# A change to a kernel

A Trainium2 kernel in raw Bass. Each change is traced through the code before it is run; then its result is given, and at the end why.

## The inputs

From the reference program:

~~~python
D_MODEL = 1024
BATCH = 1
SEQ = 512
DEPTH = 1
MEM_LEN = 256
RET_HEADS = 4
RET_HEAD_DIM = 128
RET_WIDTH = RET_HEADS * RET_HEAD_DIM
DIFF_HEADS = 4
DIFF_HALF_DIM = 64
DIFF_V_DIM = 2 * DIFF_HALF_DIM
DIFF_WIDTH = DIFF_HEADS * DIFF_V_DIM
MIX_WIDTH = RET_WIDTH + DIFF_WIDTH
IN_COLS = 4 * RET_WIDTH + 3 * DIFF_WIDTH
MEM_HEADS = 4
MEM_HEAD_DIM = D_MODEL // MEM_HEADS
D_FF = 2816
CHUNK = 128
Q_BLOCK = 128
EPS = 1e-6
NEG_BIG = -1e30
NEG_INF = -1e30
BIG = 1e30
NSA_HEADS = 16
NSA_GROUPS = 4
NSA_HPG = NSA_HEADS // NSA_GROUPS
NSA_DH = 64
NSA_SCALE = NSA_DH ** -0.5
CMP_BLOCK = 32
CMP_STRIDE = 16
CMP_HIDDEN = 128
SEL_BLOCK = 64
SEL_TOPK = 16
N_LOCAL_FORCED = 2
WINDOW = 512
SEL_QBLOCK = 32
WIN_QBLOCK = 128
ML_HEADS = 4
ML_DH = 128
ML_CHUNK = 64
CONV_WIDTH = 4
MEM_DH = 128
MEM_SCALE = MEM_DH ** -0.5
D_FF_2 = -(-8 * D_MODEL // (3 * 256)) * 256
N_BRANCH = 3
NSA_Q = NSA_HEADS * NSA_DH
NSA_KV = NSA_GROUPS * NSA_DH
ML_W = ML_HEADS * ML_DH
def setup_inputs(seed=0):
    out = dict(first_inputs(seed))
    for name, value in second_inputs(seed + 1).items():
        if name != "x":
            out[name + "_2"] = value
    return out
def setup_inputs(seed=0):
    import zlib
    import numpy as np
    out = dict(_drawn_inputs(seed))
    spreads = {}
    factors = {'norm_ffn1': 3.304,
     'ret_norm': 5.545,
     'diff_q_norm': 4.184,
     'diff_k_norm': 4.155,
     'diff_norm': 3.497,
     'norm_mem_q': 8.0,
     'norm_mem_kv': 8.0,
     'mem_q_norm': 8.0,
     'mem_k_norm': 8.0,
     'norm_ffn2': 6.054,
     'cmp_pe_k_2': 64.0,
     'ml_conv_b_2': 28.545,
     'g_mem_2': 5.377,
     'cmp_w1_k_2': 5.018,
     'cmp_w2_k_2': 5.064,
     'cmp_pe_v_2': 8.0,
     'ml_head_g_2': 8.0}
    for name, (base, spread) in spreads.items():
        noise = np.random.default_rng([zlib.crc32(name.encode()), seed]).standard_normal(out[name].shape)
        drawn = base * np.exp(spread * noise) if base else spread * noise
        out[name] = __import__('jax').numpy.asarray(drawn.astype(out[name].dtype))
    for name, factor in factors.items():
        out[name] = (out[name] * factor).astype(out[name].dtype)
    return out
~~~

## The kernel

This version passes the check below. Parts that the changes do not touch are left out, as marked.

~~~python
from contextlib import ExitStack, contextmanager
import numpy as np
import concourse.bass as bass
from concourse import mybir
F32 = mybir.dt.float32
F32R = mybir.dt.float32r
ACT = mybir.ActivationFunctionType
ALU = mybir.AluOpType
AX = mybir.AxisListType
P = 128
D = 1024
T = 512
M = 256
KD = D // P
TT = T // P
MT = M // P
FF = 2816
KF = FF // P
EPS = 1e-6
NEG = -1e30
HEADS = 4
CMP_L, CMP_S, CMP_N = 32, 16, 31
GATE_COLS = 56
GROUPS = 4
# ... lines 25 to 38 left out
K_ID, K_ONE, K_BLK = 0, 128, 256
K_BASE = 384
K_CAUS = 0
K_CAUST = 512
K_CUM = 1024
# ... lines 44 to 65 stand in the diff
KV1 = dict(products=16, pieces=2, free0=2, free1=2, free2=2, free3=2, free4=1, free5=1, free6=1, free7=1, sqs=1, rcp=1, rinv=1,
# ... lines 67 to 73 stand in the diff
NSA = dict(products=4, splits=4, highs=4, free0=1, free1=1, free2=1, free3=1 + NP, heads=1, twins=1,
           scores=8 + NJ, free4=4 + NP, free5=4 + NP, cmps=4, exps=4 + NJ,
           dve=20 + NJ, probs=4 + NJ, turned=4 + NJ, free6=4 + NP, outs=2, free7=2)
GATES = dict(outs=1, free7=1, gates=1, acts=5, free2=1, dve=4, stats=2, free3=2, turned=1, free6=1)
SPREAD = dict(scores=8, free4=4, free5=4)
ML = dict(products=4, splits=4, highs=4, free0=2, free1=1, free2=1, heads=1, dve=15, convs=2, exps=4, scores=4, free4=2,
          free5=2, outs=1, turned=1, free6=1, free7=1, sqs=1, stats=1, free3=1, rcp=1, rinv=1, cats=1)
MEM2 = dict(products=3, splits=1, highs=1, free0=1, free1=1, free2=1, scores=4, free4=2, free5=2, negmax=4, exps=4,
            dve=4, probs=4, turned=4, free6=4, outs=1, free7=1)
MERGE = dict(products=6, splits=3, highs=3, free0=3, free1=3, dve=2)
STREAM = [
    (KF // 2, FFN_UP, [8] * 4), (1, FFN_DOWN, [k for k in CHUNKS for _ in range(KD)]),
    (1, KV1, [8] * 16), (1, MIX, [8] * 36), (1, MEMA, [8] * 16),
    (KF // 2, FFN_UP, [8] * 4), (1, FFN_DOWN, [k for k in CHUNKS for _ in range(KD)]),
# ... lines 88 to 101 left out
    def at(self, name, more=0):
        value = self.base.get(name, 0) + more
        if self.turn is not None and self.events.get(name, 0):
            value = self.turn * self.events[name] + value
        return value
    def past(self, events, turns=1):
        for name, k in events.items():
            self.base[name] = self.base.get(name, 0) + k * turns
        for slot, k in slot_loads(events):
            self.base[f"loads{slot}"] = self.base.get(f"loads{slot}", 0) + k * turns
# ... lines 112 to 119 left out
def build(nc, xT, memT, mem2T, par, con, tab, headtab, w8, w7, w4, gatew, cmpw1, cmpw2, outT):
    with ExitStack() as ctx:
# ... lines 122 to 125 left out
        def sem(name):
            return ctx.enter_context(nc.semaphore(name))
        bank = [ctx.enter_context(nc.psum_tensor(f"bank{b}", [P, 512], F32)) for b in range(8)]
# ... lines 129 to 143 left out
        ssum = sb("ssum", T)
        var = sb("var", T)
        rinv = sb("rinv", T)
# ... lines 147 to 167 left out
        sq = sc
# ... lines 169 to 193 left out
        ident, ones, blocks64 = consts[:, K_ID:K_ID + P], consts[:, K_ONE:K_ONE + P], consts[:, K_BLK:K_BLK + P]
        negmax, esum = lanes[:, 0:2], lanes[:, 4:8]
        negmax4, maxs4, vsum = lanes[:, 0:4], lanes[:, 20:24], lanes[:, 24:40]
        ms, root_ms = hp[:, 0:8], hp[:, 8:16]
# ... lines 198 to 216 left out
        free = [sem(f"bank{b}_free") for b in range(8)]
        products = sem("panel_products")
        stats = sem("sums_over_partitions")
        scores = sem("scores_made")
        turned = sem("probs_turned")
        outs = sem("attention_out")
# ... lines 223 to 228 stand in the diff
        h32s = sem("h_tiles")
        hlos = sem("h_low_parts")
        xs = sem("x_tiles")
        negmaxs = sem("negated_maxima")
        probs = sem("probabilities")
        cmps = sem("shifted_compressed_scores")
        cats = sem("head_outputs")
# ... lines 236 to 238 left out
        rinvs = sem("inverse_rms")
        squares = sem("squares")
        sqs = sem("head_squares")
        hhis = sem("h_high_parts")
# ... lines 243 to 245 left out
        sums = sem("square_sums")
        cleared = sem("sum_cleared")
        highs = sem("panel_high_parts")
        splits = sem("panels_split")
# ... lines 250 to 253 left out
        def _(sp):
# ... lines 255 to 322 left out
            for k in range(KD):
                sp.wait_ge(xs, done + k + 1)
# ... lines 325 to 327 left out
        def _(pool):
# ... lines 329 to 332 left out
            def clear_sum(stat):
                pool.wait_ge(stats, n.at("stats", stat))
                pool.memset(ssum[:, :], 0.0).then_inc(cleared, 1)
            def add_square(k, parity, width=T):
                pool.wait_ge(squares, n.at("squares", k + 1))
                pool.wait_ge(sums, n.at("sums", k))
                pool.tensor_tensor(ssum[:, 0:width], ssum[:, 0:width], sq[:, parity, 0:width],
                                   ALU.add).then_inc(sums, 1)
# ... lines 341 to 347 stand in the diff
                    pool.wait_ge(loaded[j], 16 * n.at(f"loads{j}", load))
                    pool.wait_ge(products, n.at("products", product))
                w, (high, low) = slot[j][:, 0:kt, :], (parts[nth % 2][:, c, 0:kt, :] for c in range(2))
                if product != "act":
                    pool.tensor_tensor(high, w, nought.unsqueeze(2).to_broadcast([P, KD, P]), ALU.add).then_inc(highs, 1)
                pool.wait_ge(highs, n.at("highs", nth + 1))
                pool.tensor_tensor(low, w, high.bitcast(F32), ALU.subtract).then_inc(splits, 1)
# ... lines 355 to 360 left out
            def cleared_before_turns():
                clear_sum(0)
                n.past(CLEAR)
                pool.wait_ge(cleared, n.at("cleared"))
            def ffn(memory=False):
                if memory:
                    for j in range(4):
                        if j == 2:
                            sum_tiles(0, M)
                            n.past(SQUARES)
                        split(j, j, "act")
                    n.past(FFN_UP)
                split_turns(KF // 2 - memory, FFN_UP, range(4))
                if memory:
                    n.past(MEM_NORM)
                for q in range(DOWN):
                    if q == 2:
                        cleared_before_turns()
# ... lines 379 to 386 stand in the diff
                for q in range(KD):
# ... lines 388 to 398 stand in the diff
            n.past(KV1)
            for p in range(30):
                split(p, p % RING, "act" if 10 <= p < 28 else -KV1["products"] if p < 2 else p - 1, load=1 + p // RING)
            for a, k in enumerate(LATE[3:]):
                pool.wait_ge(hhis, n.at("hhis", LATE.index(k) + 1))
                pool.tensor_tensor(hlo[:, k, :], hid[:, k, :], hhi[:, k, :].bitcast(F32), ALU.subtract).then_inc(plows, 1)
            clear_sum(0)
            pool.wait_ge(cleared, n.at("cleared", 1))
# ... lines 407 to 414 stand in the diff
                split(p, p % RING, "act" if p >= 2 else p - 1, load=1 + p // RING)
            for a in range(3):
                pool.wait_ge(hhis, n.at("hhis", a + 4))
                pool.tensor_tensor(hlo[:, a + 3, :], hid[:, a + 3, :], hhi[:, a + 3, :].bitcast(F32),
                                   ALU.subtract).then_inc(plows, 1)
            clear_sum(0)
            pool.wait_ge(cleared, n.at("cleared", 1))
# ... lines 422 to 429 stand in the diff
            sum_tiles(1)
            n.past(RESCALE)
            n.past(NORM)
# ... lines 433 to 436 left out
            pool.wait_ge(free[3], n.at("free3"))
            pool.wait_ge(free[6], n.at("free6"))
            def group_gates(i):
                pool.wait_ge(outs, n.at("outs"))
                pool.wait_ge(probs, n.at("probs"))
# ... lines 442 to 458 left out
        def _(pe):
# ... lines 460 to 472 left out
            def h_panel(nth, out, stationary_tokens=False, ready=None, between=None, moving=(hhi, hlo),
# ... lines 474 to 476 left out
                pe.wait_ge(splits, n.at("splits", nth + 1))
# ... lines 478 to 486 left out
                else:
                    for k in range(kt):
                        if ready is not None:
                            pe.wait_ge(hhis, ready - kt + k + 1)
# ... lines 491 to 494 left out
                    for k in range(kt):
                        if ready is not None:
                            pe.wait_ge(hlos, ready - kt + k + 1)
                        mm = pe.matmul(out, high[:, k, :], mlo[:, k, :], start=False, stop=(stop and k == kt - 1))
                mm.then_inc(products, 1)
            def emptied(b, more=0):
                pe.wait_ge(free[b], n.at(f"free{b}", more))
            def stat(k, matrix, *sources):
                emptied(3, k)
                width = sources[0].shape[1]
                for a, s in enumerate(sources):
# ... lines 506 to 514 stand in the diff
                    n.past(SQUARES)
                with n.turns(pe, KF // 2, FFN_UP):
                    for u in range(2):
                        emptied(0, u)
                        h_panel(2 * u, bank[0][:, :], ready=h_done if u == 0 else None)
# ... lines 520 to 526 stand in the diff
                        if c == 0:
                            emptied(m)
                        h_panel(c * KD + m, bank[m][:, :], ready=None if m else n.at("hlos", sum(CHUNKS[:c + 1])),
                                moving=stores[c % 2], kt=k, start=(c == 0), stop=(c == len(CHUNKS) - 1))
                n.past(FFN_DOWN)
            def out_product(events):
                for m in range(KD):
                    if "xs" in events and m >= 2:
                        pe.wait_ge(xs, n.at("xs", m - 1))
                    elif "xs" in events:
# ... lines 537 to 547 left out
            def turn_probs(k, tile, source, p):
                pe.wait_ge(probs, n.at("probs", p))
                emptied(6, k)
                for b in range(tile):
                    mm = pe.transpose(bank[6][:, b * P:(b + 1) * P], source[:, b * P:(b + 1) * P], ident)
                mm.then_inc(turned, 1)
            def causal_out(out, values, start=True):
                for j in range(TT):
                    mm = pe.matmul(out[:, j * P:T], values(j), PT[:, j, j * P:T], start=(start and j == 0),
                                   stop=(start and j == TT - 1), skip_group_check=not start)
                return mm
            def turns_with_tails(turns, events, turn, tails):
                for none in (True, False):
                    with n.turns(pe, 1 if none else turns - 1, events):
                        turn([None] * len(tails) if none else tails)
# ... lines 563 to 569 stand in the diff
            def memory_pass(p):
                q, at = p % 4, 2 * (p // 4)
                pe.wait_ge(loaded[p % RING], 16 * n.at(f"loads{p % RING}", 2 + p // RING * 2))
                if p == 0:
                    pe.wait_ge(mems, n.at("mems"))
                for t in range(MT):
                    if q == 0:
                        emptied(at + t)
                    out = bank[at + t][:, :].rearrange("p (a c) -> p a c", a=4)
                    for j in range(2):
                        k = 2 * q + j
                        mm = pe.matmul(out, memh[:, k, t * P:(t + 1) * P], slot[p % RING][:, j::2, :],
                                       start=(q == 0 and j == 0), stop=(q == 3 and j == 1))
# ... lines 583 to 591 stand in the diff
            for h in range(HEADS):
                for c in range(2):
                    for t in range(MT):
                        mm = pe.transpose(bank[h][:, c * M + t * P:c * M + (t + 1) * P],
                                          km[:, 2 * (h // 2) + t, (2 * (h % 2) + c) * P:(2 * (h % 2) + c + 1) * P], ident)
            mm.then_inc(turned, 1)
            for p in range(12, 16):
                memory_pass(p)
            n.past(KV1)
            h_done = n.at("hlos")
            def values(p, banks, ready=None):
                q, (high, low) = p % 4, (parts[p % 2][:, c, :, :] for c in range(2))
                pe.wait_ge(splits, n.at("splits", p + 1))
                for t in range(TT):
# ... lines 606 to 609 left out
                    for j in range(2):
                        k = 2 * q + j
                        if ready is not None and t == 0:
                            pe.wait_ge(hhis, ready - KD + k + 1)
                        pe.matmul(out, hhi[:, k, tokens], high[:, j::2, :], start=(q == 0 and j == 0), stop=False)
                        pe.matmul(out, hhi[:, k, tokens], low[:, j::2, :], start=False, stop=False)
                for t in range(TT):
                    tokens = slice(t * P, (t + 1) * P)
                    out = bank[banks[t]][:, :].rearrange("p (h c) -> p h c", h=HEADS)
                    for j in range(2):
                        k = 2 * q + j
                        if ready is not None and t == 0:
                            pe.wait_ge(hlos, ready - KD + k + 1)
                        mm = pe.matmul(out, hlo[:, k, tokens], high[:, j::2, :], start=False, stop=(q == 3 and j == 1))
                mm.then_inc(products, 1)
            def dense(p, a, b):
                out, (high, low) = bank[(p - 8) % 3][:, :], (parts[p % 2][:, c, :, :] for c in range(2))
                if a == 0:
                    pe.wait_ge(splits, n.at("splits", p + 1))
                    if p >= 31:
                        pe.wait_ge(xs, n.at("xs", p - 30))
# ... lines 631 to 989 left out
            width = (GROUPS + 1) * CMP_N
# ... lines 991 to 1112 left out
            with n.turns(pe, HEADS, MEM2):
# ... lines 1114 to 1132 left out
                mm.then_inc(outs, 1)
            branches_done = (n.at("cats"), n.at("free7"))
            with n.turns(pe, KD, MERGE):
                for j, (k0, kt) in enumerate(((0, 8), (8, 4), (12, 4))):
# ... lines 1137 to 1139 left out
                    pe.wait_ge(cats, branches_done[0])
# ... lines 1141 to 1148 left out
            norm()
            n.past(ADD_Z_LAST)
        @block.scalar
        def _(act):
# ... lines 1153 to 1158 left out
            act.dma_start(gate_w[:, :, :], gatew).then_inc(cmp_loaded, 16)
            act.dma_start(w2[:, :], cmpw2).then_inc(cmp_loaded, 16)
            def square(k, parity, source, first=False):
                if not (first and k < 2):
                    act.wait_ge(sums, n.at("sums", k - 1))
                act.activation(sq[:, parity, 0:source.shape[1]], source, ACT.Square).then_inc(squares, 1)
# ... lines 1165 to 1170 stand in the diff
            def copy(out, source, b, scale=1.0):
                act.activation(out, source, ACT.Copy, scale=scale).then_inc(free[b], 1)
            def high_part(nth, j, product, load=1, kt=KD):
# ... lines 1174 to 1176 left out
                act.activation(parts[nth % 2][:, 0, 0:kt, :], slot[j][:, 0:kt, :], ACT.Copy).then_inc(highs, 1)
            def out_product(source, written, count, events, square_of):
# ... lines 1179 to 1181 left out
                for k in range(KD):
                    act.activation(hhi[:, k, :], source[:, k, :], ACT.Copy).then_inc(hhis, 1)
# ... lines 1184 to 1189 left out
            def x_square(k):
                act.wait_ge(xs, n.at("xs", k + 1))
                square(k, k % 2, x[:, k, :])
            def z_square(k):
                act.wait_ge(products, n.at("products", k + 1))
                square(k, k % 2, bank[k % 2][:, :])
                copy(hid[:, k, :], bank[k % 2][:, :], k % 2)
            def norm(ffn=False):
# ... lines 1198 to 1204 stand in the diff
                n.past(NORM)
            def ffn_up():
                for part in EARLY:
                    last = part == EARLY[-1]
                    with n.turns(act, part[0], FFN_UP):
                        for u in range(2):
# ... lines 1211 to 1215 left out
                            act.wait_ge(free[1], n.at("free1", u - 1) if u else n.at("free1"))
# ... lines 1217 to 1221 left out
                    act.wait_ge(free[1], n.at("free1"))
                    for k in part[1]:
                        act.activation(stores[0][0][:, k, :], hid[:, k, :], ACT.Copy).then_inc(hhis, 1)
# ... lines 1225 to 1227 left out
            def z_square_down(m):
                act.wait_ge(products, n.at("products", DOWN - KD + m + 1))
                square(m, m % 2, bank[m][:, :])
                copy(big8[:, m, :], bank[m][:, :], m)
            def ffn_down(square_of, memory=False):
                def hidden_highs(c, since=0, until=None):
                    k0 = sum(CHUNKS[:c])
                    for k in range(since, until or CHUNKS[c]):
                        act.activation(stores[c % 2][0][:, k, :], hid[:, k0 + k, :], ACT.Copy).then_inc(hhis, 1)
                high_part(0, 0, -1, kt=CHUNKS[0])
                high_part(1, 1, 0, kt=CHUNKS[0])
                n.past(CLEAR)
                for q in range(2, DOWN):
                    high_part(q, q % RING, q - 1, load=1 + q // RING, kt=CHUNKS[q // KD])
                    if q == 2 and memory:
                        root(0)
                        n.past(MEM_NORM)
                    if q == 3:
                        act.wait_ge(free[1], n.at("free1"))
                        hidden_highs(1, 0, 4)
                    if q == 4:
                        hidden_highs(1, 4)
# ... lines 1250 to 1253 left out
                    if q >= DOWN - 6:
                        square_of(q - DOWN + 6)
                for k in range(6, KD):
                    square_of(k)
                n.past(FFN_DOWN)
            def ffn_of_memory(loads):
# ... lines 1260 to 1262 left out
                n.past(SQUARES)
                ffn_up()
                ffn_down(x_square_down, memory=True)
            def exponential(k, width):
                act.wait_ge(negmaxs, n.at("negmax", k + 1))
                act.activation(ex[:, k % 3, 0:width], sc[:, k % 2, 0:width], ACT.Exp, bias=negmax[:, k % 2:k % 2 + 1],
                               accum_out=esum[:, k % 3:k % 3 + 1]).then_inc(exps, 1)
            def place_turned(k, i, blocks):
                act.wait_ge(turned, n.at("turned", k + 1))
                copy(PT[:, 0:blocks, i * P:(i + 1) * P],
                     bank[6][:, 0:blocks * P].rearrange("p (a b) -> p a b", a=blocks), 6)
# ... lines 1274 to 1280 stand in the diff
            for f in range(2):
                act.wait_ge(products, n.at("products", 4 * (f + 1)))
                for t in range(MT):
                    for a in range(2):
                        at = 4 * f + 2 * t + a
                        sq_of = act.activation(hid[:, at // 2, (at % 2) * M:(at % 2 + 1) * M], bank[2 * f + t][:, a * M:(a + 1) * M], ACT.Square,
                                               accum_out=ms[:, at:at + 1])
            sq_of.then_inc(sqs, 1)
            act.wait_ge(rcp, n.at("rcp", 1))
            act.activation(root_ms, ms, ACT.Sqrt).then_inc(rinvs, 1)
            act.wait_ge(rinvs, n.at("rinv", 1))
# ... lines 1292 to 1296 left out
            act.wait_ge(turned, n.at("turned", 1))
# ... lines 1298 to 1304 left out
            def head_squares(v, b, out, gain):
                if v >= 2:
                    act.wait_ge(stats, n.at("stats", v))
                act.activation(sqh[:, v % 2, :], bank[b][:, :], ACT.Square).then_inc(sqs, 1)
                copy(out, bank[b][:, :], b, gain)
            def head_root(v, w=1):
                act.wait_ge(rcp, n.at("rcp", v + 1))
                if w == 2:
                    act.activation(rinv[:, :].rearrange("p (a b) -> p a b", b=64),
                                   ms[:, 0:8].unsqueeze(2).to_broadcast([P, 8, 64]), ACT.Sqrt).then_inc(rinvs, 1)
                else:
                    act.activation(root_ms[:, 0:4], ms[:, 0:4], ACT.Sqrt).then_inc(rinvs, 1)
            def row_exponentials(i, row):
                act.wait_ge(negmaxs, n.at("negmax", 4 * i + row + 1))
                for m in range(2):
                    a, width = 2 * (row % 2) + m, (row + 1) * P
# ... lines 1321 to 1326 left out
            def high_tile(k):
                act.activation(hhi[:, k, :], hid[:, k, :], ACT.Copy).then_inc(hhis, 1)
# ... lines 1329 to 1409 left out
            def query_tiles(h):
                for c in range(2):
                    p = 2 * h + c
                    act.wait_ge(products, n.at("products", p + 1))
                    if c == 0 and h >= 1:
                        act.wait_ge(stats, n.at("stats", h))
# ... lines 1416 to 1428 left out
            def place_pair(h, pair):
                act.wait_ge(turned, n.at("turned", 2 * h + pair + 1))
                copy(PT[:, 2 * (h % 2):2 * (h % 2) + 2, pair * M:(pair + 1) * M],
                     bank[6][:, :].rearrange("p (j n) -> p j n", j=MT), 6)
            for h in range(HEADS):
# ... lines 1434 to 1437 left out
                if h >= 1:
                    for c in range(2):
                        act.wait_ge(outs, n.at("outs", 2 * h - 1 + c))
# ... lines 1441 to 1450 left out
            for c in range(2):
                act.wait_ge(outs, n.at("outs", 7 + c))
                act.activation(hhi[:, 6 + c, :], bank[(7, 2)[c]][:, :], ACT.Copy).then_inc(hhis, 1)
# ... lines 1454 to 1458 left out
                x_square(k)
            n.past(MEMA)
            norm(ffn=True)
# ... lines 1462 to 1468 stand in the diff
            n.past(RESCALE)
            norm()
            act.wait_ge(outs, n.at("outs", 1))
            copy(gate_rows, bank[7][0:GATE_COLS, :], 7)
# ... lines 1473 to 1486 left out
            act.wait_ge(free[3], n.at("free3", 1))
# ... lines 1488 to 1492 left out
            act.wait_ge(stats, n.at("stats", 1))
# ... lines 1494 to 1496 left out
            act.wait_ge(turned, n.at("turned", 1))
# ... lines 1498 to 1504 left out
            act.wait_ge(stats, n.at("stats", 2))
# ... lines 1506 to 1508 left out
            with n.turns(act, GROUPS, NSA) as i:
# ... lines 1510 to 1533 left out
                for p in range(NP + 2):
# ... lines 1535 to 1540 left out
                    if p < NP:
                        for k in (2 * p, 2 * p + 1):
                            b, width = 4 + k % 2, (p % 4 + 1) * P
# ... lines 1544 to 1560 left out
            with n.turns(act, HEADS, ML):
# ... lines 1562 to 1570 left out
                act.wait_ge(cats, n.at("cats"))
# ... lines 1572 to 1575 left out
                act.wait_ge(turned, n.at("turned", 1))
                act.activation(var[:, :], bank[6][:, :], ACT.Abs).then_inc(free[6], 1)
# ... lines 1578 to 1580 left out
            with n.turns(act, HEADS, MEM2) as i:
# ... lines 1582 to 1592 left out
                act.wait_ge(outs, n.at("outs", 1))
                copy(hid[:, bass.ds(i + 12, 1), :].rearrange("p a t -> p (a t)"), bank[7][:, :], 7)
            high_part(0, 0, -1)
            for last in (False, True):
                with n.turns(act, 1 if last else KD - 1, MERGE):
                    high_part(1, 2, -3)
                    for j in range(3):
# ... lines 1600 to 1602 left out
                            high_part(0, 0, 5, load=2)
                        act.wait_ge(products, n.at("products", 2 * j + 1))
                        act.wait_ge(free[1], n.at("free1", j) if j < 1 else n.at("free1", j - 1))
# ... lines 1606 to 1612 stand in the diff
            n.past(ADD_Z)
# ... lines 1614 to 1624 stand in the diff
                dve.wait_ge(free[3], n.at("free3", k + 1))
                dve.reciprocal(var[:, 0:width], var[:, 0:width]).then_inc(rcp, 1)
                dve.wait_ge(rinvs, n.at("rinv", r + 1))
            def scaled(out, source, gain, width=T):
                return dve.scalar_tensor_tensor(out, source, gain, rinv[:, 0:width], ALU.mult, ALU.mult)
            def apply_norm(g):
                for k in range(KD + 2):
                    if k < KD:
                        scaled(h32[:, k, :], x[:, k, :], params[:, g + k:g + k + 1]).then_inc(h32s, 1)
                    if k >= 2:
                        a = k - 2
# ... lines 1636 to 1643 stand in the diff
                return a[:, bass.ds(k, 1), :].rearrange("p a t -> p (a t)")
            def low_part(c, k):
                high, low = (store[:, k, :] for store in stores[c % 2])
                at = sum(CHUNKS[:c]) + k
                dve.wait_ge(hhis, n.at("hhis", at + 1))
                dve.tensor_tensor(low, hid[:, at, :], high.bitcast(F32), ALU.subtract).then_inc(hlos, 1)
            def ffn_up():
                done = 0
                for turns, early in EARLY:
                    with n.turns(dve, turns, FFN_UP) as i:
                        for u in range(2):
                            dve.wait_ge(free[0], n.at("free0", u + 1))
                            dve.wait_ge(products, n.at("products", 2 * u + 2))
                            dve.tensor_tensor(tile(hid, i * 2 + (2 * done + u)), silu[:, u, :], bank[1][:, :],
                                              ALU.mult).then_inc(free[1], 1)
# ... lines 1659 to 1667 left out
            def ffn_down(memory_gain=None, into_x=True):
# ... lines 1669 to 1674 left out
                if into_x:
                    for m in range(KD):
                        dve.wait_ge(products, n.at("products", DOWN - KD + m + 1))
                        dve.scalar_tensor_tensor(x[:, m, :], bank[m][:, :], 0.5, x[:, m, :],
                                                 ALU.mult, ALU.add).then_inc(free[m], 1)
                n.past(FFN_DOWN)
            def low_parts(source):
                for k in range(KD):
                    dve.wait_ge(hhis, n.at("hhis", k + 1))
                    dve.tensor_tensor(hlo[:, k, :], source[:, k, :], hhi[:, k, :].bitcast(F32),
                                      ALU.subtract).then_inc(hlos, 1)
            def out_x():
                n.past(CLEAR)
                low_parts(hid)
                for k in range(KD):
                    dve.wait_ge(products, n.at("products", k + 1))
                    dve.tensor_tensor(x[:, k, :], bank[k % 2][:, :], x[:, k, :], ALU.add).then_inc(xs, 1)
                n.past(OUT_X)
            def masked_scores(k, width, mask, b_more=0, s_more=0):
# ... lines 1694 to 1696 left out
                dve.tensor_tensor_reduce(sc[:, k % 2, 0:width], bank[b][:, 0:width], mask, 1.0, -3e38,
                                         ALU.add, ALU.max, maxs[:, k % 2:k % 2 + 1]).then_inc(free[b], 1)
                dve.wait_ge(free[b], n.at(f"free{b}", b_more + k // 2 + 1))
                dve.tensor_scalar(negmax[:, k % 2:k % 2 + 1], maxs[:, k % 2:k % 2 + 1], -1.0, None,
                                  ALU.mult).then_inc(negmaxs, 1)
            def normalise(k, width, gate=None, d_more=0, e_more=0, buffers=(ex[:, 0, :], ex[:, 1, :], ex[:, 2, :])):
# ... lines 1703 to 1705 left out
                dve.reciprocal(r, total).then_inc(dves, 1)
                dve.wait_ge(dves, n.at("dve", d_more + k + 1))
                e = buffers[k % len(buffers)][:, 0:width]
                if gate is None:
                    dve.tensor_scalar(e, e, r, None, ALU.mult).then_inc(probs, 1)
                else:
                    dve.tensor_scalar(e, e, r, gate, ALU.mult, ALU.mult).then_inc(probs, 1)
            no_mask = tables[:, K_CAUS:K_CAUS + M]
            for s in (*free, cats, xs):
                dve.sem_inc(s, 1)
# ... lines 1716 to 1722 stand in the diff
            ffn_down(G_MEMKV)
            norm(G_MIX)
            dve.tensor_tensor(gqk, params[:, C_MQ:C_MQ + 2], params[:, C_MK:C_MK + 2], ALU.mult).then_inc(dves, 1)
            dve.wait_ge(sqs, n.at("sqs", 1))
            dve.tensor_scalar(ms, ms, 1.0 / M, EPS, ALU.mult, ALU.add).then_inc(dves, 1)
            dve.wait_ge(dves, n.at("dve", 2))
            dve.reciprocal(ms, ms).then_inc(rcp, 1)
# ... lines 1730 to 1735 left out
            def inverse_mean(v, scale, eps, w=1):
                dve.wait_ge(stats, n.at("stats", 1 + v + 1))
                s = step(dve.tensor_scalar(ms[:, 0:4 * w], bank[3][:, 0:4 * w], scale, eps, ALU.mult, ALU.add))
                dve.wait_ge(dves, n.at("dve", s))
                dve.reciprocal(ms[:, 0:4 * w], ms[:, 0:4 * w]).then_inc(rcp, 1)
            def spread_scaled(v, tile, copied, count):
                dve.wait_ge(copied, count)
                dve.wait_ge(spreads, n.at("spreads", v + 1))
                dve.tensor_tensor(tile, tile, bank[3][:, :], ALU.mult).then_inc(normed, 1)
            def decayed(i, j):
                dve.wait_ge(scores, n.at("scores", 12 * i + 8 + j + 1))
                dve.tensor_tensor(PTr[:, j, j * P:T], bank[4 + j % 2][:, 0:T - j * P], decay[:, 0:T - j * P],
                                  ALU.mult).then_inc(free[4 + j % 2], 1)
            def row_scores(i, row):
                width = (row + 1) * P
                for m in range(2):
                    a = 2 * (row % 2) + m
                    dve.wait_ge(scores, n.at("scores", 12 * i + 2 * row + m + 1))
                    dve.tensor_tensor_reduce(scm[a][:, 0:width], bank[4 + m][:, 0:width], strip[:, T - width:T], 1.0, -3e38,
                                             ALU.add, ALU.max, maxs4[:, a:a + 1]).then_inc(free[4 + m], 1)
# ... lines 1756 to 1758 left out
                dve.tensor_scalar(negmax4[:, at], maxs4[:, at], -1.0, None, ALU.mult).then_inc(negmaxs, 1)
            def row_difference(i, row):
                width, a = (row + 1) * P, 2 * (row % 2)
# ... lines 1762 to 1769 left out
                if 4 * i + row >= 2:
                    dve.wait_ge(turned, n.at("turned", 4 * i + row - 1))
                dve.scalar_tensor_tensor(o_sb[:, row % 2, 0:width], e1, r1, e0, ALU.mult, ALU.add).then_inc(probs, 1)
# ... lines 1773 to 1845 left out
            for m in range(KD):
                dve.wait_ge(products, n.at("products", 28 + m + 1))
                dve.tensor_tensor(x[:, m, :], bank[(20 + m) % 3][:, :], x[:, m, :], ALU.add).then_inc(xs, 1)
# ... lines 1849 to 1852 left out
            def memory_maxima(h, pair):
# ... lines 1854 to 1858 left out
                dve.tensor_scalar(negmax4[:, at], maxs4[:, at], -1.0, None, ALU.mult).then_inc(negmaxs, 1)
            def memory_probs(h, pair):
# ... lines 1861 to 1866 left out
                made.then_inc(probs, 1)
            for h in range(HEADS):
                dve.wait_ge(stats, n.at("stats", h + 1))
                s = step(dve.tensor_scalar(ms[:, 0:4], bank[3][:, 0:4], 1.0, M * EPS, ALU.mult, ALU.add))
                dve.wait_ge(dves, n.at("dve", s))
                dve.reciprocal(ms[:, 0:4], ms[:, 0:4]).then_inc(rcp, 1)
                dve.wait_ge(spreads, n.at("spreads", h + 1))
# ... lines 1874 to 1885 left out
            for c in range(2):
                dve.wait_ge(hhis, n.at("hhis", 7 + c))
# ... lines 1888 to 1890 left out
            for m in range(KD):
                dve.wait_ge(products, n.at("products", 8 + m + 1))
                dve.tensor_tensor(x[:, m, :], bank[m % 2][:, :], x[:, m, :], ALU.add).then_inc(xs, 1)
            assert done[0] == MEMA["dve"], done
            n.past(MEMA)
            norm(G_FFN2)
# ... lines 1897 to 1903 stand in the diff
            norm(G_PRE2)
            dve.wait_ge(acts, 1)
            g4 = bank[2][:, 0:TT * GATE_COLS].rearrange("p (t c) -> p t c", t=TT)
            dve.tensor_tensor(ifp[:, :, :], g4[:, :, 48:56],
                              params[:, C_GATEB:C_GATEB + 8].unsqueeze(1).to_broadcast([P, TT, 8]),
                              ALU.add).then_inc(free[2], 1)
# ... lines 1910 to 1915 left out
            dve.wait_ge(turned, n.at("turned", 1))
# ... lines 1917 to 1921 left out
            dve.wait_ge(stats, n.at("stats", 1))
            dve.tensor_tensor(rows[0:4, 2, :], bank[3][0:4, :], rows[0:4, 1, :], ALU.add).then_inc(free[3], 1)
            dve.wait_ge(stats, n.at("stats", 2))
# ... lines 1925 to 1931 left out
            dve.wait_ge(turned, n.at("turned", 2))
# ... lines 1933 to 1938 left out
            with n.turns(dve, GROUPS, NSA):
# ... lines 1940 to 1944 left out
                def front(s):
                    c4 = sc[:, s % 2, 0:P].rearrange("p (a b) -> p a b", a=4)[:, :, 0:CMP_N]
                    add = tables[:, K_CADD + s * CMP_N:K_CADD + (s + 1) * CMP_N]
                    for odd in range(2):
                        dve.wait_ge(scores, n.at("scores", 2 * s + odd + 1))
                        dve.tensor_tensor(c4[:, odd::2, :],
                                          bank[4 + odd][:, 0:64].rearrange("p (a b) -> p a b", a=2)[:, :, 0:CMP_N],
                                          add.unsqueeze(1).to_broadcast([P, 2, CMP_N]),
                                          ALU.add).then_inc(free[4 + odd], 1)
# ... lines 1954 to 1979 left out
                for p in range(NP + 1):
                    if p < NP:
                        width = (p % 4 + 1) * P
# ... lines 1983 to 1997 left out
            with n.turns(dve, HEADS, ML) as i:
# ... lines 1999 to 2003 left out
                for c in range(2):
                    dve.wait_ge(free[c], n.at(f"free{c}", 1))
                    y = o_sb[:, c, :]
                    for tap in range(4):
                        w = hp[:, 4 * c + tap:4 * c + tap + 1]
                        if tap == 0:
                            dve.tensor_scalar(y, xp[:, c, 0:T], w, None, ALU.mult).then_inc(dves, 1)
                        else:
                            dve.wait_ge(dves, n.at("dve", 4 * c + tap))
                            dve.scalar_tensor_tensor(y, xp[:, c, tap:tap + T], w, y, ALU.mult, ALU.add).then_inc(dves, 1)
                for j in range(TT):
                    w = T - j * P
                    dve.scalar_tensor_tensor(hid[:, 18 + j, 0:w], negM[:, bass.ds(i, 1), j * P:T].rearrange("p a t -> p (a t)"),
                                             hp[:, 12 + j:13 + j], tables[:, K_CAUST:K_CAUST + w],
                                             ALU.add, ALU.add).then_inc(dves, 1)
                for j in range(TT):
# ... lines 2020 to 2022 left out
                    dve.scalar_tensor_tensor(PT[:, j, j * P:T], bank[b][:, 0:w], P ** -0.5, hid[:, 18 + j, 0:w],
                                             ALU.mult, ALU.mult).then_inc(free[b], 1)
                dve.wait_ge(free[6], n.at("free6", 1))
                dve.tensor_tensor(var[:, :], var[:, :], tile(emb, i), ALU.max).then_inc(dves, 1)
                dve.wait_ge(dves, n.at("dve", 13))
                dve.reciprocal(var[:, :], var[:, :]).then_inc(dves, 1)
                dve.wait_ge(dves, n.at("dve", 14))
                dve.wait_ge(outs, n.at("outs", 1))
                dve.tensor_tensor(o_sb[:, 0, :], bank[7][:, :], var[:, :], ALU.mult).then_inc(free[7], 1)
# ... lines 2032 to 2034 left out
                dve.wait_ge(free[0], n.at("free0", 2))
                dve.tensor_tensor(tile(hid, i + 8), o_sb[:, 1, :], silu[:, 0, :], ALU.mult).then_inc(cats, 1)
            with n.turns(dve, HEADS, MEM2):
                for s in range(TT + 1):
                    if s < TT:
                        masked_scores(s, M, no_mask)
                    if s >= 1:
                        normalise(s - 1, M)
            with n.turns(dve, KD, MERGE) as i:
                for j in range(3):
                    dve.wait_ge(free[0], n.at("free0", j + 1))
                    dve.wait_ge(products, n.at("products", 2 * j + 2))
                    dve.tensor_tensor(ex[:, j, :], silu[:, j, :], bank[1][:, :], ALU.mult).then_inc(free[1], 1)
                    if j == 1:
                        dve.wait_ge(free[1], n.at("free1", 2))
                        dve.tensor_tensor(sc[:, 0, :], ex[:, 0, :], ex[:, 1, :], ALU.add).then_inc(dves, 1)
                dve.wait_ge(free[1], n.at("free1", 3))
# ... lines 2052 to 2058 stand in the diff
                    if k >= 1:
                        dve.wait_ge(dves, n.at("dve", k))
                        dve.tensor_tensor(x[:, k - 1, :], x[:, k - 1, :], z[:, k - 1, :], ALU.add).then_inc(xs, 1)
# ... lines 2062 to 2064 left out
            n.past(OUT_Z)
            add_z(hid, G_POST2, ADD_Z)
            norm(G_PREF2)
            ffn_up()
            ffn_down(into_x=False)
            add_z(big8, G_POSTF2, ADD_Z_LAST)
TOTAL = {"xs": 1 + 2 * KD + 3 * KD}
# ... lines 2072 to 2107 left out
    def cols(start, width=P):
        return slice(start, start + width)
    def two(a, b, width=64):
# ... lines 2111 to 2195 left out
~~~

## The check

Each version is built for the chip and then run in the instruction-level simulator with its race detector on. The run must end, and the outputs must be finite and agree with the reference within bounds. A version can fail by a data race, a semaphore race, a deadlock, NaN or inf, wrong values, a read of memory that it has not written, or a refusal by the build. The simulator fills memory that was never written with NaN and refuses most reads of bytes that still belong to an earlier tile. The race detector takes semaphore waits and drains, with what follows from them, as order. Queue order serves between TensorE's matmuls and transposes, except in the row-tile case below; on another engine it does not order a compute instruction's write after an earlier compute instruction's read, whatever the distance. It also counts as data races, when nothing orders them, two engines on one PSUM bank and 32-partition quadrant, reads included; two matmuls from different row tiles of one tiling mode into one bank and quadrant; and two Pool instructions in which different Q7 cores both read or both write the same 16 partitions, the cores being counted from each operand's start partition. A wait on an engine's compute instruction covers its earlier compute instructions. Most reads of SBUF or PSUM bytes last written under another tensor's name are refused, padding included.

## Change 1, to the kernel above

~~~diff
--- before.py
+++ after.py
@@ -44,22 +44,23 @@
 K_CADD = 1536
 K_CMUL = K_CADD + TT * CMP_N
 NTAB = K_CMUL + TT * CMP_N
-NORM = dict(stats=1, free3=1, rcp=1, rinv=1, h32s=KD, hhis=KD, hlos=KD)
+NORM = dict(stats=1, free3=1, rcp=1, roots=1, spreads=1, h32s=KD, hhis=KD, hlos=KD)
 SQUARES = dict(squares=KD, sums=KD, cleared=1)
+START = dict(squares=KD, sums=KD - 1, cleared=1)
 CLEAR = dict(cleared=1)
-RESCALE = dict(stats=1, free3=1, rcp=1, rinv=1, xs=KD, squares=KD, sums=KD, cleared=1)
+RESCALE = dict(stats=1, free3=1, rcp=1, roots=1, spreads=1, xs=KD, squares=KD, sums=KD - 1, cleared=1)
 FFN_UP = dict(products=4, splits=4, highs=4, free0=2, free1=2)
 DOWN = len(CHUNKS) * KD
-FFN_DOWN = dict(products=DOWN, splits=DOWN, highs=DOWN, hhis=KF, hlos=KF, squares=KD, sums=KD,
+FFN_DOWN = dict(products=DOWN, splits=DOWN, highs=DOWN, hhis=KF, hlos=KF, squares=KD, sums=KD - 1,
                 **{f"free{b}": 1 for b in range(8)})
 OUT_X = dict(products=8, splits=8, highs=8, hhis=KD, hlos=KD, xs=8, squares=8, sums=8)
-OUT_Z = dict(products=8, splits=8, highs=8, hhis=KD, hlos=KD, free0=4, free1=4, squares=8, sums=8)
-ADD_Z = dict(stats=1, free3=1, rcp=1, rinv=1, dve=KD, xs=KD, squares=KD, sums=KD, cleared=1)
-ADD_Z_LAST = dict(stats=1, free3=1, rcp=1, rinv=1, dve=KD, xs=KD)
+OUT_Z = dict(products=8, splits=8, highs=8, hhis=KD, hlos=KD, free0=4, free1=4, squares=KD, sums=KD - 1)
+ADD_Z = dict(stats=1, free3=1, rcp=1, roots=1, spreads=1, dve=KD, xs=KD, squares=KD, sums=KD - 1, cleared=1)
+ADD_Z_LAST = dict(stats=1, free3=1, rcp=1, roots=1, spreads=1, dve=KD, xs=KD)
 MEM_NORM = dict(stats=1, free3=1, rcp=1, rinv=1, mems=1)
 MIX = dict(products=36, splits=36, highs=36, free0=8, free1=8, free2=7, free3=2, free4=25, free5=25, free6=17, free7=9,
            strips=4, decays=4, scores=48, stats=17, spreads=16, sqs=16, rcp=16, rinv=16, normed=16, negmax=16, exps=32,
-           dve=71, probs=16, turned=16, outs=8, gated=3, cats=4, hhis=KD, hlos=KD, plows=3, xs=8, squares=8, sums=8,
+           dve=71, probs=16, turned=16, outs=8, gated=3, cats=4, hhis=KD, hlos=KD, plows=3, xs=8, squares=KD, sums=KD - 1,
            cleared=1)
 NORM_Q, NORM_K, NORM_D, NORM_R = (0, 3, 7, 11), (1, 5, 9, 13), (2, 6, 10, 14), (4, 8, 12, 15)
 LATE = (0, 1, 2, 4, 5, 6)
@@ -67,7 +68,7 @@
            turned=1, dve=2)
 MEMA = dict(products=16, splits=16, highs=16, free0=4, free1=4, free2=4, free4=4, free5=4, free6=8, free7=4, stats=4,
             spreads=4, sqs=4, rcp=4, rinv=4, normed=4, scores=8, negmax=8, dve=20, probs=8, turned=8, outs=8, hhis=KD,
-            hlos=KD, plows=3, xs=8, squares=8, sums=8, cleared=1)
+            hlos=KD, plows=3, xs=8, squares=KD, sums=KD - 1, cleared=1)
 NJ = 32
 CMP = dict(products=4, splits=4, highs=4, free0=2, free1=2, dve=2, acts=2, stats=2, free3=2, turned=2, free6=2)
 NP = NJ // 2
@@ -223,6 +224,8 @@
         gates_made = sem("gates_made")
         rcp = sem("reciprocal_mean_square")
         spreads = sem("inverse_rms_spread")
+        roots = sem("column_roots")
+        meant = sem("column_means")
         normed = sem("head_normed")
         gated = sem("gate_silus")
         plows = sem("low_parts_by_pool")
@@ -341,7 +344,7 @@
             def sum_tiles(stat, width=T):
                 clear_sum(stat)
                 pool.wait_ge(cleared, n.at("cleared", 1))
-                for k in range(KD):
+                for k in range(KD if width == M else KD - 1):
                     add_square(k, k % 2, width)
             def split(nth, j, product=None, kt=KD, load=1):
                 if product != "act":
@@ -379,8 +382,7 @@
                     split(q, q % RING, "act", CHUNKS[q // KD])
                     if q >= DOWN - 6:
                         add_square(q - DOWN + 6, q % 2)
-                for k in range(6, KD):
-                    add_square(k, k % 2)
+                add_square(6, 0)
                 n.past(FFN_DOWN)
             def out_product(events):
                 cleared_before_turns()
@@ -388,11 +390,10 @@
                     split(q, q % RING, "act")
                     if q >= 2:
                         add_square(q - 2, q % 2)
-                for k in range(KD - 2, KD):
-                    add_square(k, k % 2)
+                add_square(6, 0)
                 n.past(events)
             sum_tiles(0)
-            n.past(SQUARES)
+            n.past(START)
             n.past(NORM)
             ffn(True)
             n.past(NORM)
@@ -407,8 +408,7 @@
             for p in range(30, 36):
                 split(p, p % RING, "act")
                 add_square(p - 30, p % 2)
-            for k in range(KD - 2, KD):
-                add_square(k, k % 2)
+            add_square(6, 0)
             n.past(MIX)
             n.past(NORM)
             for p in range(10):
@@ -422,8 +422,7 @@
             for p in range(10, 16):
                 split(p, p % RING, "act")
                 add_square(p - 10, p % 2)
-            for k in range(KD - 2, KD):
-                add_square(k, k % 2)
+            add_square(6, 0)
             n.past(MEMA)
             n.past(NORM)
             ffn(True)
@@ -506,9 +505,28 @@
                     mm = pe.matmul(bank[3][:, 0:width], matrix, s, start=(a == 0),
                                    stop=(a == len(sources) - 1))
                 mm.then_inc(stats, 1)
-            def norm(width=T):
+            def memory_norm():
                 pe.wait_ge(sums, n.at("sums"))
-                stat(0, ones, ssum[:, 0:width])
+                stat(0, ones, ssum[:, 0:M])
+            def norm_columns():
+                pe.wait_ge(sums, n.at("sums"))
+                emptied(3)
+                for t in range(TT):
+                    pe.matmul(bank[3][:, t:t + 1], ssum[:, t * P:(t + 1) * P], ones[:, 0:1], start=(t == 0), stop=False,
+                              skip_group_check=True)
+                pe.wait_ge(squares, n.at("squares"))
+                for t in range(TT):
+                    mm = pe.matmul(bank[3][:, t:t + 1], sq[:, 1, t * P:(t + 1) * P], ones[:, 0:1], start=False,
+                                   stop=(t == TT - 1), skip_group_check=True)
+                mm.then_inc(stats, 1)
+            def norm_spread():
+                pe.wait_ge(roots, n.at("roots", 1))
+                for t in range(TT):
+                    mm = pe.transpose(bank[3][:, t * P:(t + 1) * P], root_ms[:, t:t + 1].to_broadcast([P, P]), ident)
+                mm.then_inc(spreads, 1)
+            def norm():
+                norm_columns()
+                norm_spread()
             def ffn(memory=False):
                 h_done = n.at("hlos")
                 if memory:
@@ -520,7 +538,7 @@
                         emptied(1, u)
                         h_panel(2 * u + 1, bank[1][:, :])
                 if memory:
-                    norm(M)
+                    memory_norm()
                     n.past(MEM_NORM)
                 for c, k in enumerate(CHUNKS):
                     for m in range(KD):
@@ -563,7 +581,7 @@
                 for tail in tails:
                     tail()
             pe.wait_ge(consts_loaded, 16)
-            n.past(SQUARES)
+            n.past(START)
             norm()
             n.past(NORM)
             ffn(True)
@@ -583,9 +601,11 @@
                 mm.then_inc(products, 1)
             memory_pass(0)
             memory_pass(1)
-            norm()
+            norm_columns()
+            memory_pass(2)
+            norm_spread()
             n.past(NORM)
-            for p in range(2, 12):
+            for p in range(3, 12):
                 memory_pass(p)
             for b in range(4):
                 emptied(b, 1)
@@ -1165,6 +1185,11 @@
             def root(k):
                 act.wait_ge(rcp, n.at("rcp", k + 1))
                 act.activation(rinv[:, :], var[:, :], ACT.Sqrt).then_inc(rinvs, 1)
+            def column_root():
+                act.wait_ge(rcp, n.at("rcp", 1))
+                act.activation(root_ms[:, 0:4], ms[:, 0:4], ACT.Sqrt).then_inc(roots, 1)
+                act.wait_ge(spreads, n.at("spreads", 1))
+                copy(rinv[:, :], bank[3][:, :], 3)
             def head_square(k, half, source, read):
                 act.wait_ge(stats, n.at("stats", read))
                 act.activation(sqh[:, half, 0:source.shape[1]], source, ACT.Square).then_inc(sqs, 1)
@@ -1198,7 +1223,7 @@
                 if ffn:
                     for u in range(2):
                         high_part(u, u, u - RING if n.base.get("products", 0) else None)
-                root(0)
+                column_root()
                 for k in range(KD):
                     act.wait_ge(h32s, n.at("h32s", k + 1))
                     act.activation(hhi[:, k, :], h32[:, k, :], ACT.Copy).then_inc(hhis, 1)
@@ -1274,7 +1299,7 @@
             act.wait_ge(x_loaded, 16)
             for k in range(KD):
                 square(k, k % 2, x[:, k, :], first=True)
-            n.past(SQUARES)
+            n.past(START)
             norm(ffn=True)
             ffn_of_memory(1)
             norm()
@@ -1462,7 +1487,7 @@
             ffn_of_memory(2)
             act.wait_ge(products, n.at("products"))
             act.dma_start(w1c[:, :, :], cmpw1).then_inc(cmp_loaded, 16)
-            root(0)
+            column_root()
             for k in range(KD):
                 act.wait_ge(xs, n.at("xs", k + 1))
                 square(k, k % 2, x[:, k, :])
@@ -1606,7 +1631,7 @@
                         act.activation(silu[:, j, :], bank[0][:, :], ACT.Sigmoid).then_inc(free[0], 1)
             n.past(CLEAR)
             out_product(big8, dves, n.at("dve"), OUT_Z, z_square)
-            root(0)
+            column_root()
             for k in range(KD):
                 act.wait_ge(xs, n.at("xs", k + 1))
                 square(k, k % 2, x[:, k, :])
@@ -1614,11 +1639,12 @@
             norm(ffn=True)
             ffn_up()
             ffn_down(z_square_down)
-            root(0)
+            column_root()
             n.past(ADD_Z_LAST)
         @block.vector
         def _(dve):
             n = Counts()
+            means = [0]
             def reciprocal_mean(k, r, scale, eps, width=T):
                 dve.wait_ge(stats, n.at("stats", k + 1))
                 dve.tensor_scalar(var[:, 0:width], bank[3][:, 0:width], scale, eps, ALU.mult, ALU.add).then_inc(free[3], 1)
@@ -1636,8 +1662,15 @@
                         dve.wait_ge(hhis, n.at("hhis", a + 1))
                         dve.tensor_tensor(hlo[:, a, :], h32[:, a, :], hhi[:, a, :].bitcast(F32),
                                           ALU.subtract).then_inc(hlos, 1)
+            def column_mean():
+                dve.wait_ge(stats, n.at("stats", 1))
+                dve.tensor_scalar(ms[:, 0:4], bank[3][:, 0:4], 1.0 / D, EPS, ALU.mult, ALU.add).then_inc(meant, 1)
+                means[0] += 1
+                dve.wait_ge(meant, means[0])
+                dve.reciprocal(ms[:, 0:4], ms[:, 0:4]).then_inc(rcp, 1)
+                dve.wait_ge(free[3], n.at("free3", 1))
             def norm(g):
-                reciprocal_mean(0, 0, 1.0 / D, EPS)
+                column_mean()
                 apply_norm(g)
                 n.past(NORM)
             def tile(a, k):
@@ -1716,7 +1749,7 @@
             dve.wait_ge(params_loaded, 16)
             dve.wait_ge(tables_loaded, 16)
             dve.tensor_scalar(tables[:, K_CAUS:K_CAUS + T], tables[:, K_CAUS:K_CAUS + T], -1.0, None, ALU.mult)
-            n.past(SQUARES)
+            n.past(START)
             norm(G_FFN1)
             n.past(SQUARES)
             ffn_up()
@@ -1897,7 +1930,7 @@
             n.past(SQUARES)
             ffn_up()
             ffn_down(G_MEM2)
-            reciprocal_mean(0, 0, 1.0 / D, EPS)
+            column_mean()
             for k in range(KD):
                 scaled(x[:, k, :], x[:, k, :], params[:, G_OUT + k:G_OUT + k + 1]).then_inc(xs, 1)
             n.past(RESCALE)
@@ -2052,7 +2085,7 @@
                 dve.wait_ge(dves, n.at("dve", 1))
                 dve.tensor_tensor(tile(big8, i), sc[:, 0, :], ex[:, 2, :], ALU.add).then_inc(dves, 1)
             def add_z(z, g, events):
-                reciprocal_mean(0, 0, 1.0 / D, EPS)
+                column_mean()
                 for k in range(KD + 1):
                     if k < KD:
                         scaled(z[:, k, :], z[:, k, :], params[:, g + k:g + k + 1]).then_inc(dves, 1)
~~~

### Trace

1. The hunks in order.
 - Constants: NORM, RESCALE, ADD_Z and ADD_Z_LAST trade `rinv=1` for `roots=1, spreads=1`. START is new. `sums` becomes KD-1 in START, RESCALE, FFN_DOWN, OUT_Z, ADD_Z, MIX and MEMA. SQUARES and OUT_X keep 8.
 - Semaphores `roots` and `meant` are added.
 - Pool: seven adds instead of eight, except at width M.
 - PE: `norm` splits into `norm_columns` (bank 3, ssum, sq[:,1], ones) and `norm_spread` (bank 3, root_ms, ident). `memory_norm` keeps the old form.
 - PE: START at the beginning. In KV1, memory_pass(2) moves between the two halves.
 - ACT: `column_root` replaces `root(0)` in `norm` and at the three other calls in the diff.
 - DVE: `column_mean` replaces `reciprocal_mean` in `norm`, in `add_z` and before the RESCALE loop, and START is used.

2. Are the pool adds seven everywhere a phase says seven? `sum_tiles` at T runs k=0..6. In `ffn`, the last six panels give adds 0..5, and `add_square(6, 0)` makes seven. `out_product` has q=2..7, which is 0..5, then 6. MIX has p=30..35 and MEMA p=10..15, six each, then 6. The memory sum has width 256 == M, so eight adds, counted by SQUARES with sums=KD. OUT_X still says 8. Its only printed user is `out_x`, whose call does not appear; STREAM's printed entries show MIX and MEMA in its place. Counts agree.

3. Does the eighth square enter the sum? Square 7 goes to sq[:,1]. PE waits `squares` at its base, after all eight, then accumulates `sq[:, 1, t*P:(t+1)*P]`. Square 7 itself waits sums >= base+6, so adds 0..5 are finished, including add 5, the last reader of parity 1. Add 6 reads parity 0, which nothing rewrites in that round.

4. The next round's square(0) waits only `n.at("sums", -1)`, which now covers add 5 and not add 6. Can it overwrite sq[:,0] under add 6? PE's `pe.wait_ge(sums, n.at("sums"))` covers add 6, then come stats, DVE's rcp, and ACT's `column_root` wait on rcp. Every printed ACT round has `column_root` between the two. The same chain puts PE's read of sq[:,1] before square(1). DVE's users of sc also pass `column_mean`, which waits stats. After the memory round there are eight adds, and base-1 is add 6, as needed. This is ordered.

5. ssum: `clear_sum(1)` in RESCALE waits stats base+1, incremented on the last column matmul. Matmuls complete in program order, so the ssum reads are over. In FFN, `clear_sum(0)` follows n.past(NORM) or MEM_NORM, so it covers the same stat.

6. PSUM bits in bank 3. t=0 has start=True, which clears the bank's bits. t=1..3 have start=False on clear bits in columns 1..3, so they overwrite and set. The second four find set bits and add. The Trainium skill's PSUM page states that one `first_mm` on the first matmul of a bank, with disjoint columns, works. Stationary [128,128], moving [128,1], output [128,1]: token sums land on partitions, four columns. Legal in shape, and all fp32.

7. The spread: `transpose(bank[3][:, t*P:(t+1)*P], root_ms[:, t:t+1].to_broadcast([P, P]), ident)` gives out[i,j] = root[j], the inverse root for token tP+j on every partition. Four blocks fill 512 columns. This is the layout that `scaled` expects from rinv. Reciprocal then Sqrt gives 1/rms as before, and the scale 1/D is applied once.

8. Bank 3 order: PE columns -> stats -> DVE reads [:,0:4] -> meant -> reciprocal -> rcp -> ACT sqrt -> roots -> PE overwrites -> spreads -> ACT `copy(rinv, bank[3], 3)` -> free3. The overwrite follows DVE's read. There is one free3 per norm, matching `free3=1`. With the initial `sem_inc`, DVE's wait has the same base+1 form that the old one had. ACT and DVE never touch bank 3 together.

9. ms and root_ms. The DVE in-place reciprocal waits `meant`, and `means[0]` counts calls; all printed calls stand outside turn loops, so the literal is right. The next column_mean writes ms after ACT's sqrt has read it: DVE waited free3, whose copy follows spreads. root_ms is rewritten by ACT after `spreads`, so PE has read it. In KV1 ACT writes `ms[:, at:at + 1]` after its own sqrt read: its wait on spreads follows from roots, so that is ordered too.

10. rinv: ACT writes it after rcp, and rcp comes after all of DVE's earlier `scaled` reads. The memory `root(0)` also writes rinv after rcp, with `MEM_NORM` still counting rinv. NORM no longer increments `rinvs`, and its base no longer counts it: consistent. DVE's wait on free3 also covers ACT's earlier copies into hid or big8, needed by `add_z`; the old rinvs wait did the same.

11. hp beyond the norms. ms and root_ms are hp[:,0:16], and ML reads hp[:,4c+tap] and hp[:,12+j]. The loads of hp are left out. RESCALE, NORM(G_PRE2) and ADD_Z now write hp. If a first-head load were issued before those norms it would be damaged. The ML reads stand in a per-head turn loop, after NSA, which suggests a load per turn; the printed lines do not settle it. ADD_Z comes after ML.

12. memory_pass(2) before `norm_spread`: q=2, at=0, so banks 0 and 1, with no `emptied` and no touch of bank 3. NORM contains neither products nor free0, so its counts do not depend on the move. Does it block the norm? It waits for slot 2's loads; the printed wait names the same count as before, and PE has already finished the down products. Passes 3..11 follow, so all sixteen remain. Pass 4 first uses banks 2 and 3, after n.past(NORM), and `emptied(3)` then waits for ACT's copy.

13. Spreads counts: MIX 16 and MEMA 4 stay, and each norm adds 1 in the bases of PE, ACT and DVE. `n.at("spreads", v + 1)` in MIX therefore starts after the norm's one. START replaces SQUARES at the start in pool, PE, ACT and DVE. sp's early lines are left out; its printed wait is on xs.

14. A cycle? PE norm_spread needs ACT; ACT needs DVE's rcp; DVE needs stats, posted before. In `norm(ffn=True)`, ACT's high parts precede column_root, and need only their slots' loads and earlier products. Nothing circles.

15. Weighing: no printed line gives a fault. The riskiest new access is PE's late read of sq[:,1], closed by stats -> rcp -> `column_root` before any new square. The residue is hp's hidden loading and unseen PE calls. The forecast is that the version passes.

Verdict before the run: it passes the check (chance of passing: 83 in 100).

### Result

The version read memory that it had not written, or went out of bounds.

~~~text
RuntimeError: Attempt to read data for sbuf tensor var (id: 25) accessed memory that's partially uninitialized
~~~

## Why change 1 failed

Another version passed the same check. Against the failing version:

~~~diff
--- before.py
+++ after.py
@@ -1182,9 +1182,9 @@
                 if not (first and k < 2):
                     act.wait_ge(sums, n.at("sums", k - 1))
                 act.activation(sq[:, parity, 0:source.shape[1]], source, ACT.Square).then_inc(squares, 1)
-            def root(k):
+            def root(k, width=T):
                 act.wait_ge(rcp, n.at("rcp", k + 1))
-                act.activation(rinv[:, :], var[:, :], ACT.Sqrt).then_inc(rinvs, 1)
+                act.activation(rinv[:, 0:width], var[:, 0:width], ACT.Sqrt).then_inc(rinvs, 1)
             def column_root():
                 act.wait_ge(rcp, n.at("rcp", 1))
                 act.activation(root_ms[:, 0:4], ms[:, 0:4], ACT.Sqrt).then_inc(roots, 1)
@@ -1265,7 +1265,7 @@
                 for q in range(2, DOWN):
                     high_part(q, q % RING, q - 1, load=1 + q // RING, kt=CHUNKS[q // KD])
                     if q == 2 and memory:
-                        root(0)
+                        root(0, M)
                         n.past(MEM_NORM)
                     if q == 3:
                         act.wait_ge(free[1], n.at("free1"))
~~~

The deciding rule comes from the message: an instruction may not read `var` bytes that were never written. In the old kernel the first norm ran `reciprocal_mean(0, 0, 1.0 / D, EPS)` at its default width T, so DVE wrote all 512 columns of `var` before the first memory norm.

The change sends that norm through `column_mean`, which writes only `ms[:, 0:4]`. The next user is the memory norm. Its sums fill `ssum[:, 0:M]`. Its DVE call is not printed, but the passing run, which reads only `var[:, 0:M]` there, shows that those 256 columns are written. ACT then runs the unchanged `root(0)`, whose `act.activation(rinv[:, :], var[:, :], ACT.Sqrt)` reads 512 columns. Columns 256 to 511 have no earlier printed writer, hence "partially uninitialized".

The repair's `root(0, M)` with `var[:, 0:width]` removes the excess read, so it cures the fault.

On a chip, not run, the roots of leftover bytes would land in the upper half of `rinv`. The memory norm works on M columns, and the next `copy(rinv[:, :], bank[3][:, :], 3)` rewrites the whole tile. The code thus points to an objection by the checker only.

The trace in hindsight. Step 10 went wrong. It says "The memory `root(0)` also writes rinv after rcp" and checks the order of that write, but never asks who now writes the source, `var[:, :]`. It assumed without checking that a path left unedited keeps its inputs.

The printed diff shows otherwise. `norm` loses `reciprocal_mean(0, 0, 1.0 / D, EPS)`, and START is followed by `norm(G_FFN1)`, then by the memory branch with `memory_norm` at width M. Comparing `var[:, 0:width]` in `reciprocal_mean` with `var[:, :]` in `root` exposes the missing half. Step 15 then ranked the late read of `sq[:,1]` as the riskiest access and overlooked this read.

Steps 2 to 9 and 12 hold on a recount: seven adds, square 7 waiting for six of them, and pass 4 the first on banks 2 and 3.

To carry over. When a change takes away a full-width write of a scratch tile, list every remaining reader of that tile, unedited helpers included, and compare each reader's width with what the remaining writers cover before it.
